# First chunk of the RWKV stage: a set-up product moved between engines, and filler matmuls on TensorE

A Trainium2 kernel in raw Bass, reviewed for correctness before it was run.

## The reference

~~~python
import jax
import jax.numpy as jnp
from jax import lax
import numpy as np
D_MODEL = 1024
BATCH = 1
SEQ = 512
DEPTH = 2
N_MIXERS = 2
N_ATTN_LAYERS = (DEPTH + 1) // 2
N_RWKV_LAYERS = DEPTH // 2
HEAD_DIM = 64
N_HEADS = D_MODEL // HEAD_DIM
N_META = 16
BLOCK = 128
D_FF = ((-(-8 * D_MODEL // 3)) + 255) // 256 * 256
DECAY_LORA = max(32, int(round(1.8 * D_MODEL ** 0.5 / 32)) * 32)
AAA_LORA = max(32, int(round(1.8 * D_MODEL ** 0.5 / 32)) * 32)
MV_LORA = max(32, int(round(1.3 * D_MODEL ** 0.5 / 32)) * 32)
GATE_LORA = max(32, int(round(0.6 * D_MODEL ** 0.8 / 32)) * 32)
RMS_EPS = 1e-6
GN_EPS = 64e-5
L2_EPS = 1e-12
kernel_name = 'hybrid_stickbreak_rwkv7_block'
def rms_norm(x, g):
    xf = x.astype(jnp.float32)
    y = xf * lax.rsqrt(jnp.mean(xf * xf, axis=-1, keepdims=True) + RMS_EPS)
    return (y * g.astype(jnp.float32)).astype(x.dtype)
def swiglu(h, w_in, w_out):
    gate, up = jnp.split(jnp.einsum('btd,df->btf', h, w_in), 2, axis=-1)
    return jnp.einsum('btf,fd->btd', jax.nn.silu(gate) * up, w_out)
def stick_breaking_attention(h, w_qkv, w_o):
    B, T, D = h.shape
    q, k, v = jnp.split(jnp.einsum('btd,de->bte', h, w_qkv), 3, axis=-1)
    pad = (-N_META) % BLOCK
    tail = (-(T + pad)) % BLOCK
    Tp = T + pad + tail
    def heads(u):
        u = u.reshape(B, T, N_HEADS, HEAD_DIM).transpose(0, 2, 1, 3)
        return jnp.pad(u, ((0, 0), (0, 0), (pad, tail), (0, 0)))
    qh, kh, vh = heads(q), heads(k), heads(v)
    scale = HEAD_DIM ** -0.5
    outs = []
    for blk in range(Tp // BLOCK):
        L = (blk + 1) * BLOCK
        qb = qh[:, :, blk * BLOCK:L]
        kb = kh[:, :, :L]
        vb = vh[:, :, :L]
        z = jnp.einsum('bhtd,bhsd->bhts', qb, kb).astype(jnp.float32) * scale
        t_idx = blk * BLOCK + jnp.arange(BLOCK)
        s_idx = jnp.arange(L)
        mask = (s_idx[None, :] < t_idx[:, None]) & (s_idx[None, :] >= pad)
        log_beta = jax.nn.log_sigmoid(z)
        log_rest = jnp.where(mask, jax.nn.log_sigmoid(-z), 0.0)
        later = lax.cumsum(log_rest, axis=3, reverse=True) - log_rest
        att = jnp.where(mask, jnp.exp(log_beta + later), 0.0)
        outs.append(jnp.einsum('bhts,bhsd->bhtd', att.astype(vb.dtype), vb))
    o = jnp.concatenate(outs, axis=2)[:, :, pad:pad + T]
    o = o.transpose(0, 2, 1, 3).reshape(B, T, D)
    return jnp.einsum('btd,de->bte', o, w_o), v
def rwkv7_time_mix(h, v_first, mu, w_rkv, w_o, w0, w1, w2, a0, a1, a2, v0, v1, v2,
                   g1, g2, k_k, k_a, r_k, ln_x_w, ln_x_b):
    B, T, D = h.shape
    xx = jnp.pad(h, ((0, 0), (1, 0), (0, 0)))[:, :-1] - h
    xs = h[None] + xx[None] * mu[:, None, None, :]
    rkv = jnp.einsum('nbtd,nde->nbte', xs[:3], w_rkv)
    r, k, v = rkv[0], rkv[1], rkv[2]
    xv, xw, xa, xg = xs[2], xs[3], xs[4], xs[5]
    w_log = -jax.nn.softplus(-(w0 + jnp.einsum('btl,ld->btd', jnp.tanh(xw @ w1), w2)).astype(jnp.float32)) - 0.5
    decay = jnp.exp(-jnp.exp(w_log))
    v = v + (v_first - v) * jax.nn.sigmoid(v0 + (xv @ v1) @ v2)
    a = jax.nn.sigmoid(a0 + (xa @ a1) @ a2)
    g = jax.nn.sigmoid(xg @ g1) @ g2
    def hs(u):
        return u.astype(jnp.float32).reshape(B, T, N_HEADS, HEAD_DIM)
    kk = hs(k * k_k)
    kk = kk / jnp.maximum(jnp.sqrt(jnp.sum(kk * kk, axis=-1, keepdims=True)), L2_EPS)
    k = k * (1.0 + (a - 1.0) * k_a)
    r_h, k_h, v_h, a_h, w_h = hs(r), hs(k), hs(v), hs(a), hs(decay)
    def step(S, inp):
        r_t, w_t, k_t, v_t, a_t, b_t = inp
        sa = jnp.einsum('bhij,bhj->bhi', S, a_t)
        S = (S * w_t[:, :, None, :] + sa[..., None] * b_t[:, :, None, :]
             + v_t[..., None] * k_t[:, :, None, :])
        return S, jnp.einsum('bhij,bhj->bhi', S, r_t)
    seq_in = tuple(u.transpose(1, 0, 2, 3) for u in (r_h, w_h, k_h, v_h, -kk, kk * a_h))
    S0 = jnp.zeros((B, N_HEADS, HEAD_DIM, HEAD_DIM), jnp.float32)
    _, y = lax.scan(step, S0, seq_in)
    y = y.transpose(1, 0, 2, 3)
    mean = jnp.mean(y, axis=-1, keepdims=True)
    var = jnp.mean(jnp.square(y - mean), axis=-1, keepdims=True)
    y = ((y - mean) * lax.rsqrt(var + GN_EPS) * ln_x_w.astype(jnp.float32).reshape(N_HEADS, HEAD_DIM)
         + ln_x_b.astype(jnp.float32).reshape(N_HEADS, HEAD_DIM))
    bonus = jnp.sum(r_h * k_h * r_k.astype(jnp.float32), axis=-1, keepdims=True) * v_h
    y = (y + bonus).reshape(B, T, D).astype(h.dtype)
    return jnp.einsum('btd,de->bte', y * g, w_o)
def setup_inputs(seed: int = 0) -> dict:
    key = jax.random.key(seed)
    ks = jax.random.split(key, 32)
    D, H, N, F = D_MODEL, N_HEADS, HEAD_DIM, D_FF
    NA, NR = N_ATTN_LAYERS, N_RWKV_LAYERS
    def nrm(k, shape, scale):
        return jax.random.normal(k, shape, jnp.float32) * scale
    return {
        'x': nrm(ks[0], (BATCH, SEQ, D), 1.0),
        'meta_tokens': nrm(ks[1], (N_META, D), 1.0),
        'attn_norm': 1.0 + nrm(ks[2], (NA, D), 0.05),
        'w_qkv': nrm(ks[3], (NA, D, 3 * D), D ** -0.5),
        'w_o_attn': nrm(ks[4], (NA, D, D), D ** -0.5),
        'rwkv_norm': 1.0 + nrm(ks[5], (NR, D), 0.05),
        'rwkv_mu': jax.random.uniform(ks[6], (NR, 6, D), jnp.float32),
        'w_rkv': nrm(ks[7], (NR, 3, D, D), D ** -0.5),
        'w_o_rwkv': nrm(ks[8], (NR, D, D), D ** -0.5),
        'w0': jax.random.uniform(ks[9], (NR, D), jnp.float32, minval=-6.5, maxval=-1.5),
        'w1': nrm(ks[10], (NR, D, DECAY_LORA), D ** -0.5),
        'w2': nrm(ks[11], (NR, DECAY_LORA, D), DECAY_LORA ** -0.5),
        'a0': nrm(ks[12], (NR, D), 0.1),
        'a1': nrm(ks[13], (NR, D, AAA_LORA), D ** -0.5),
        'a2': nrm(ks[14], (NR, AAA_LORA, D), AAA_LORA ** -0.5),
        'v0': 1.0 + nrm(ks[15], (NR, D), 0.1),
        'v1': nrm(ks[16], (NR, D, MV_LORA), D ** -0.5),
        'v2': nrm(ks[17], (NR, MV_LORA, D), MV_LORA ** -0.5),
        'g1': nrm(ks[18], (NR, D, GATE_LORA), D ** -0.5),
        'g2': nrm(ks[19], (NR, GATE_LORA, D), GATE_LORA ** -0.5),
        'k_k': 0.85 + nrm(ks[20], (NR, D), 0.05),
        'k_a': 1.0 + nrm(ks[21], (NR, D), 0.05),
        'r_k': nrm(ks[22], (NR, H, N), 0.1),
        'ln_x_w': 1.0 + nrm(ks[23], (NR, D), 0.05),
        'ln_x_b': nrm(ks[24], (NR, D), 0.01),
        'ffn_norm': 1.0 + nrm(ks[25], (DEPTH, D), 0.05),
        'w_ffn_in': nrm(ks[26], (DEPTH, D, 2 * F), D ** -0.5),
        'w_ffn_out': nrm(ks[27], (DEPTH, F, D), F ** -0.5),
        'final_norm': 1.0 + nrm(ks[28], (D,), 0.05),
    }
def reference(x, meta_tokens, attn_norm, w_qkv, w_o_attn, rwkv_norm, rwkv_mu, w_rkv, w_o_rwkv,
              w0, w1, w2, a0, a1, a2, v0, v1, v2, g1, g2, k_k, k_a, r_k, ln_x_w, ln_x_b,
              ffn_norm, w_ffn_in, w_ffn_out, final_norm):
    B = x.shape[0]
    meta = jnp.broadcast_to(meta_tokens[None].astype(x.dtype), (B, N_META, D_MODEL))
    h = jnp.concatenate([meta, x], axis=1)
    v_first = None
    for i in range(DEPTH):
        j = i // N_MIXERS
        if i % N_MIXERS == 0:
            mix, v_layer = stick_breaking_attention(rms_norm(h, attn_norm[j]), w_qkv[j], w_o_attn[j])
            if v_first is None:
                v_first = v_layer
        else:
            mix = rwkv7_time_mix(rms_norm(h, rwkv_norm[j]), v_first, rwkv_mu[j], w_rkv[j], w_o_rwkv[j],
                                 w0[j], w1[j], w2[j], a0[j], a1[j], a2[j], v0[j], v1[j], v2[j],
                                 g1[j], g2[j], k_k[j], k_a[j], r_k[j], ln_x_w[j], ln_x_b[j])
        h = h + mix
        h = h + swiglu(rms_norm(h, ffn_norm[i]), w_ffn_in[i], w_ffn_out[i])
    return rms_norm(h[:, N_META:], final_norm)
_drawn_inputs = setup_inputs
def setup_inputs(seed=0):
    import zlib
    import numpy as np
    out = dict(_drawn_inputs(seed))
    spreads = {}
    factors = {'w1': 2.951,
     'w2': 2.902,
     'a0': 3.776,
     'v0': 72.452,
     'k_k': 2.712,
     'ln_x_w': 2.853,
     'ln_x_b': 8.0,
     'v1': 2.739,
     'v2': 2.753}
    for name, (base, spread) in spreads.items():
        noise = np.random.default_rng([zlib.crc32(name.encode()), seed]).standard_normal(out[name].shape)
        drawn = base * np.exp(spread * noise) if base else spread * noise
        out[name] = jnp.asarray(drawn.astype(out[name].dtype))
    for name, factor in factors.items():
        out[name] = (out[name] * factor).astype(out[name].dtype)
    return out
~~~

## The kernel before

This version passed the check below.

Parts that the change does not touch are left out, as marked.

~~~python
import math
import concourse.bass as bass
from concourse import mybir
from concourse.alu_op_type import AluOpType as ALU
from contextlib import ExitStack
F32 = mybir.dt.float32
F32R = mybir.dt.float32r
BF16 = mybir.dt.bfloat16
ACT = mybir.ActivationFunctionType
ds = bass.ds
P = 128
D = 1024
T = 528
META = 16
SEQ = T - META
KT = D // P
HALF = T // 2
DFF = 2816
FT = DFF // P
FHALF = FT // 2
H = 16
HD = 64
RMS_EPS = 1e-6
GN_EPS = 64e-5
MASKED = -1.0e30
GROUPS = SEQ // P
C = 64
CHUNKS = -(-T // C)
TP = CHUNKS * C
PAD = TP - T
DECAY = -math.exp(-0.5)
LEVELS = 6
LORA = {'w': ('w1', 'w2', 64), 'a': ('a1', 'a2', 64), 'v': ('v1', 'v2', 32)}
G_PARTS, G_REST = (slice(0, 128), slice(128, 160)), 32
SBUF_END = 229344
INPUTS = ['x', 'meta_tokens', 'attn_norm', 'w_qkv', 'w_o_attn', 'rwkv_norm', 'rwkv_mu', 'w_rkv', 'w_o_rwkv',
          'w0', 'w1', 'w2', 'a0', 'a1', 'a2', 'v0', 'v1', 'v2', 'g1', 'g2', 'k_k', 'k_a', 'r_k', 'ln_x_w', 'ln_x_b',
          'ffn_norm', 'w_ffn_in', 'w_ffn_out', 'final_norm']
VECTORS = [('attn_norm', 0), ('rwkv_norm', 0), ('mu', 0), ('mu', 1), ('mu', 2), ('mu', 3), ('mu', 4), ('mu', 5),
           ('w0', 0), ('a0', 0), ('v0', 0), ('k_k', 0), ('k_a', 0), ('r_k', 0), ('ln_x_w', 0), ('ln_x_b', 0),
           ('ffn_norm', 0), ('ffn_norm', 1), ('final_norm', 0)]
HALVES = 32
class State:
    pass
class Counter:
    def __init__(self, nc, ctx, name, start=0):
        self.h = ctx.enter_context(nc.semaphore(name))
# ... lines 48 to 50 left out
def setup(nc, d, ctx):
# ... lines 52 to 54 left out
    k.sb = lambda name, shape, dt=F32: ctx.enter_context(nc.sbuf_tensor(name, shape, dt))
# ... lines 56 to 71 left out
    k.psg = ctx.enter_context(nc.psum_tensor("psg", [P, 4, 512], F32))
    k.psx = ctx.enter_context(nc.psum_tensor("psx", [P, 4, 512], F32))
# ... lines 74 to 85 left out
    k.res_kept = nc.dram_tensor("res_kept", [P, KT, T], F32).ap()
# ... lines 87 to 120 left out
PIECES = [(0, 0, 512, 0, META), (1, 0, 400, 1, 128), (1, 400, 32, 0, 0), (2, 0, 272, 2, 256), (2, 272, 144, 3, 384),
          (2, 416, 16, 4, 512)]
BANK_AT = [0, 512, 944]
SCORES = 1376
NEAR = [(slice(0, 1), 512, slice(0, 512)), (slice(1, 3), 432, slice(512, SCORES))]
EXP_MAX = 40.0
PAIRS = H // 2
ROWS_AHEAD = 3
ATT_UNITS = 3 * PAIRS
# ... lines 130 to 132 left out
class Attention:
# ... lines 134 to 148 left out
    def memory(self):
# ... lines 150 to 152 left out
        b.o_hi, b.o_lo = (area.tile(f"o_{n}", [P, KT, T], F32R) for n in ("hi", "lo"))
        b.o_end = area.at
        b.tok = area.tile("tok", [P, 5, D])
        b.rows = area.tile("rows", [P, 2, P])
        b.sq = [area.tile(f"x_sq{q}", [P, T]) for q in range(2)]
        b.acc = area.tile("x_acc", [P, T])
        b.q, b.kk, b.v = area.tile("q_pair", [P, T]), area.tile("k_pair", [P, 5 * P]), area.tile("v_pair", [P, T])
        b.vtok = area.tile("vtok", [P, 5, P])
        b.work = [area.tile(f"cst{n}", [P, P]) for n in range(3)]
        b.neg = area.tile("neg", [P, 2, P], BF16)
        b.ident_b = area.tile("ident_b", [P, P], BF16)
        b.tri, b.minus = (area.tile(n, [P, P], F32R) for n in ("tri", "minus"))
        b.rest = [area.tile(f"rest{n}", [P, SCORES]) for n in range(2)]
        b.rest_hi, b.rest_lo = ([area.tile(f"rest_{x}{n}", [P, SCORES], F32R) for n in range(2)] for x in ("hi", "lo"))
        b.sum_hi, b.sum_lo = ([area.tile(f"sum_{x}{n}", [P, SCORES - 512], F32R) for n in range(2)] for x in ("hi", "lo"))
# ... lines 168 to 646 left out
MLP_UNITS = KT + 2 * (2 * FHALF + KT)
MLP_FIRST_UNITS = MLP_UNITS + KT
class Mlp:
# ... lines 650 to 979 left out
    def tensor(self, pe, b):
        k, nc = self.k, self.k.nc
        def begin(i):
# ... lines 983 to 985 left out
            return u
        def products(i, rows, x_hi, x_lo, count, spans=None):
            return unit_products(k, pe, self.u0 + i, rows, spans or self.spans, x_hi, x_lo, 0, count - 1)
        for m in range(KT):
            if m < 2:
# ... lines 991 to 1038 left out
        if self.tail:
            self.tail_turn(pe, b, KT - 1)
            self.tail_sums(pe, b)
    def part(self, pe, i, t, x_hi, x_lo, count, c):
        k, (at, size) = self.k, self.spans[c]
        j = (self.u0 + i) % 2
        hi, lo = x_hi[:, t, at:at + size], x_lo[:, t, at:at + size]
        for n, (w, x) in enumerate(((k.w_hi[j], hi), (k.w_hi[j], lo), (k.w_lo[j], hi))):
            done = k.nc.tensor.matmul(self.bank(i, c), w[:, t, :], x, start=t == 0 and n == 0,
                                      stop=t == count - 1 and n == 2)
        return done
    def run(self, b, out=None):
# ... lines 1051 to 1086 left out
def mlp_first(k, att, wo, stages, nxt, r):
# ... lines 1088 to 1092 left out
    b.mid_hi, b.mid_lo = (mids.tile(f"mid_{p}", [P, FHALF, T], F32R) for p in ("hi", "lo"))
    b.gate, b.sig, b.up, b.acc = (rows.tile(n, [P, T]) for n in ("gate", "sig", "up", "acc"))
    b.sq = [rows.tile(f"row_sq{q}", [P, T]) for q in range(2)]
    Mlp(k, 0, wo, stages, nxt, att).run(b)
def mlp_last(k, wo, stages, out, r):
# ... lines 1098 to 1110 left out
    b.rs4 = late.tile("rs4", [P, GROUPS])
    b.tok = late.tile("tok_out", [P, GROUPS, D])
    Mlp(k, 1, wo, stages, None, Output(k, r)).run(b, out)
def build_program(nc, d, out):
    with ExitStack() as ctx:
        k = setup(nc, d, ctx)
        k.v_first = nc.dram_tensor("v_first", [P, KT, T], F32).ap()
# ... lines 1118 to 1159 left out
AHEAD = 8
V2, W2, G1, A1, A2 = 2, 11, 14, 20, 22
V_UNITS = (0, 1, 3, 4, 5, 6, 7, 8)
K_UNITS = (9, 10, 12, 13, 16, 17, 18, 19)
R_UNITS = (21, 23, 24, 25, 26, 27, 28, 29)
FRONT_UNITS = 30
MIX_V, MIX_W, MIX_K, MIX_G, MIX_A, MIX_R = (KT * n for n in range(6))
class Front:
# ... lines 1168 to 1315 left out
    def sync(self, sp):
        k, r = self.k, self.r
        for i in range(2, FRONT_UNITS):
# ... lines 1319 to 1323 left out
            if i == 3:
                sp.wait_ge(self.rs_r.h, 2)
                sp.dma_start(r.kk_in[:, :, PAD:TP], k.v_first).then_inc(self.vf_in.h, 16)
                sp.dma_start(k.res_kept, k.res[:]).then_inc(self.spilled.h, 16)
    def scalar(self, act):
# ... lines 1329 to 1362 left out
        def k_evict(m):
            act.wait_ge(self.v_step.h, 3 * m + 3)
            evict(r.kk_in, K_UNITS, m)
        def square(m):
            if m >= 2:
                act.wait_ge(self.sums_d.h, m - 1)
            self.wait_freed(act, K_UNITS[m] if m else W2)
            nc.scalar.activation(r.sq[m % 2][:].rearrange("p (a b) -> p a b", a=2), real(r.kk_in, m), ACT.Square,
                                 scale=vcol(k, 'k_k')(m))
            nc.scalar.activation(r.sq_hi[m % 2][:].rearrange("p (a b) -> p a b", a=2), real(r.kk_in, m), ACT.Square,
                                 scale=vcol(k, 'k_k')(m)).then_inc(self.sq_r.h, 1)
        def key_scale(m):
# ... lines 1375 to 1483 left out
        self.wait_freed(act, G1 + 1)
        nc.scalar.activation(r.ghid_hi[:], r.ghid[:], ACT.Copy).then_inc(self.gh_hi.h, 1)
        r_evict(1)
        self.weights_hi(act, 26)
# ... lines 1488 to 1502 left out
        nc.scalar.activation(r.ch.w_ext[:, :, 1:C + 1], r.gs[:, :, 0:C], ACT.Exp, scale=DECAY)
        nc.scalar.activation(r.ch.w_inv[:], r.gs[:, :, 0:C], ACT.Exp, scale=-DECAY).then_inc(r.ch.exps.h, 1)
        r_evict(6)
        r_evict(7)
    def vector(self, dve):
# ... lines 1508 to 1515 left out
        def v_evict(m):
            first, out = r.kk_in[:, m, PAD:TP], r.vv[:, m, PAD:TP]
            self.wait_freed(dve, V_UNITS[m] if m else V2)
            nc.vector.tensor_tensor(first, first, out, ALU.subtract).then_inc(self.v_step.h, 1)
# ... lines 1520 to 1530 left out
        def key_unit(m):
            dve.wait_ge(self.spread_d.h, m + 1)
            nc.vector.scalar_tensor_tensor(real(r.xn, m), real(r.kk_in, m), vcol(k, 'k_k')(m),
                                           k.psx[:, 2 * (m % 2):2 * (m % 2) + 2, 0:HALF], ALU.mult,
                                           ALU.mult).then_inc(self.kk_r.h, 1)
            dve.wait_ge(self.ka_r.h, m + 1)
            nc.vector.tensor_tensor(real(r.kk_in, m), real(r.kk_in, m), r.ka[m % 2].rearrange("p (a b) -> p a b", a=2),
                                    ALU.mult).then_inc(self.kk_r.h, 1)
        def square_low(m):
# ... lines 1540 to 1632 left out
        nc.vector.tensor_scalar(r.n16[:].rearrange("p (a b) -> p a b", a=2), k.psx[0:2 * HALVES, 0:2, 0:HALF], 1e-24,
                                None, ALU.max).then_inc(self.norm_r.h, 1)
        self.weights_lo(dve, 23)
        running(4)
        running(5)
        self.weights_lo(dve, 24)
        dve.wait_ge(self.norm_r.h, 2)
        nc.vector.reciprocal(r.n16[:], r.n16[:]).then_inc(self.norm_r.h, 1)
        self.weights_lo(dve, 25)
        low = slice(HALVES, 2 * HALVES)
        dve.wait_ge(self.norm_r.h, 4)
        nc.vector.tensor_tensor(r.n_split[low, :], r.n16[low, :], r.n_split[low, :].bitcast(F32),
                                ALU.subtract).then_inc(self.norm_r.h, 1)
        running(6)
        running(7)
        self.weights_lo(dve, 26)
        dve.wait_ge(self.gh_hi.h, 1)
        nc.vector.tensor_tensor(r.ghid_lo, r.ghid[:, 0, :], r.ghid_hi[:, 0, :].bitcast(F32), ALU.subtract)
        for at in (G_REST, 3 * G_REST):
            part = slice(at, at + G_REST)
            nc.vector.tensor_tensor(r.ghid_hi[part, 1, :], r.ghid[part, 1, :], r.ghid_hi[part, 1, :].bitcast(F32), ALU.subtract)
        key_unit(0)
        key_unit(1)
        self.weights_lo(dve, 27)
        key_unit(2)
        key_unit(3)
        self.weights_lo(dve, 28)
        key_unit(4)
        key_unit(5)
        self.weights_lo(dve, 29)
        key_unit(6)
        key_unit(7)
        nc.vector.memset(r.ch.w_ext[:, :, 0:1], 1.0).then_inc(self.v_step.h, 1)
        dve.wait_ge(self.v_step.h, 3 * KT + 1)
        dve.wait_ge(r.ch.exps.h, 1)
        dve.wait_ge(self.pads_r.h, 6)
        dve.wait_ge(self.kk_r.h, 2 * KT)
        nc.vector.tensor_tensor(r.ch.ar0[:, :, 0, :], r.xn[:, :, 0:C], r.ch.w_ext[:, :, 0:C], ALU.mult)
    def gpsimd(self, pool):
        k, r, nc = self.k, self.r, self.k.nc
        n = VECTORS.index(('k_a', 0))
        at = VECTORS.index(('mu', 0))
        nc.gpsimd.tensor_scalar(r.omu[:], k.vec[:, at:at + 6, :], -1.0, 1.0, ALU.mult, ALU.add).then_inc(self.const_r.h, 1)
        nc.gpsimd.tensor_scalar(r.omka[:], k.vec[:, n, :], -1.0, 1.0, ALU.mult, ALU.add)
        nc.gpsimd.memset(r.heads[:], 0.0).then_inc(k.pads.h, 1)
        pool.wait_ge(k.pads.h, 1)
        nc.gpsimd.memset(r.heads[0:HD, 0:HD], 1.0)
        nc.gpsimd.memset(r.heads[HD:P, HD:P], 1.0).then_inc(k.pads.h, 1)
        pool.wait_ge(k.pads.h, 2)
        pick, put = r.pick_raw, r.put_raw
        nc.gpsimd.memset(pick[:], 1.0).then_inc(k.pads.h, 1)
        nc.gpsimd.memset(put[:], 1.0).then_inc(k.pads.h, 1)
        pool.wait_ge(k.pads.h, 4)
        n = 4
        for part in (slice(0, HALVES), slice(HALVES, 2 * HALVES)):
            for base, sign in ((0, 1), (HD - 1, -1)):
                nc.gpsimd.affine_select(out=pick[:, :, part], in_=pick[:, :, part], compare_op=ALU.is_ge, fill=0.0, base=base,
                                        pattern=[[2 * HD * sign, KT], [-HD * sign, HALVES]],
                                        channel_multiplier=sign).then_inc(k.pads.h, 1)
                pool.wait_ge(k.pads.h, n + 1)
                nc.gpsimd.affine_select(out=put[part], in_=put[part], compare_op=ALU.is_ge, fill=0.0, base=base,
                                        pattern=[[2 * HD * sign, KT], [sign, P]],
                                        channel_multiplier=-HD * sign).then_inc(k.pads.h, 1)
                pool.wait_ge(k.pads.h, n + 2)
                n += 2
        nc.gpsimd.tensor_copy(r.pick[:], pick[:]).then_inc(k.pads.h, 1)
        nc.gpsimd.tensor_copy(r.put[:], put[:]).then_inc(k.pads.h, 1)
        chunk_masks(k, r.ch, pool)
        pool.wait_ge(self.rs_r.h, 1)
        nc.gpsimd.memset(r.xn[:, :, 0:1], 0.0).then_inc(self.pads_r.h, 1)
        pool.wait_ge(self.rs_r.h, 2)
        nc.gpsimd.memset(r.reset[:], 1.0).then_inc(k.pads.h, 1)
        pool.wait_ge(k.pads.h, 15)
        nc.gpsimd.memset(r.reset[:].rearrange("p (c t) -> p c t", t=C)[:, :, 0:1], 0.0)
        for t in (r.aa, r.vv, r.kk_in, r.gs):
            if t is r.gs:
                pool.wait_ge(self.small_d.h, 1)
            nc.gpsimd.memset(t[:, :, 0:PAD], 0.0).then_inc(self.pads_r.h, 1)
        pool.wait_ge(self.mix_r.h, 7 * KT)
        nc.gpsimd.memset(r.xn[:, :, 0:PAD], 0.0).then_inc(self.pads_r.h, 1)
        for m in range(KT):
            pool.wait_ge(self.kk_r.h, 2 * m + 1)
            pool.wait_ge(self.ka_r.h, m + 1)
            done = nc.gpsimd.tensor_tensor(r.aa[:, m, PAD:TP], r.aa[:, m, PAD:TP], r.xn[:, m, PAD:TP], ALU.mult)
        done.then_inc(k.pads.h, 1)
        pool.wait_ge(k.pads.h, 16)
        pool.wait_ge(r.ch.exps.h, 1)
        pool.wait_ge(self.sums_d.h, KT)
        pool.wait_ge(self.kk_r.h, 2 * KT)
        nc.gpsimd.tensor_tensor(r.ch.bk[:, :, 0, :], r.aa[:, :, 0:C], r.ch.w_inv[:], ALU.mult)
        nc.gpsimd.tensor_tensor(r.ch.bk[:, :, 1, :], r.kk_in[:, :, 0:C], r.ch.w_inv[:], ALU.mult)
    def tensor(self, pe, second_sums):
        k, r, nc = self.k, self.r, self.k.nc
        def begin(i):
            u = self.u0 + i
            pe.wait_ge(k.lo_ready[u % 2].h, u // 2 + 1)
            pe.wait_ge(k.psum_free[u % 2].h, u // 2 + 1)
            return u % 2
        def row_products(i, n, c, beside=None, each=3):
            j, t = (self.u0 + i) % 2, n % KT
            hi, lo = self.dest(n)
            at, size = self.spans(n)[c]
            for a, (w, x) in enumerate(((k.w_hi[j], hi), (k.w_hi[j], lo), (k.w_lo[j], hi))):
                done = nc.tensor.matmul(k.psg[:, 2 * j + c, 0:size], w[:, t, :], x[:, at:at + size],
                                        start=t == 0 and a == 0, stop=t == KT - 1 and a == 2)
                if beside is not None and a % each == each - 1:
                    beside()
            if t == KT - 1 and c == len(self.spans(n)) - 1:
                done.then_inc(k.unit_done[j].h, 1)
        def unit(i, first):
            begin(i)
            for c in range(len(self.spans(first))):
                for t in range(KT):
                    row_products(i, first + t, c)
        def unit_by_rows(i, first):
            begin(i)
            for t in range(KT):
                self.wait_low(pe, first + t)
                for c in range(len(self.spans(first))):
                    row_products(i, first + t, c)
        def second_begin(i):
            u = self.u0 + i
            pe.wait_ge(k.lo_ready[u % 2].h, u // 2 + 1)
            pe.sem_inc(k.psum_free[u % 2].h, 1)
        def second_row(i, which, m):
            j = (self.u0 + i) % 2
            s = KT * which + m
            if s >= 2:
                pe.wait_ge(self.turn_r.h, s - 1)
# ... lines 1762 to 1863 left out
        unit(R_UNITS[2], MIX_R)
        unit(R_UNITS[3], MIX_R)
        spread(0, 1)
        unit(R_UNITS[4], MIX_R)
        spread(2, 3)
        unit(R_UNITS[5], MIX_R)
        spread(4, 5)
        unit(R_UNITS[6], MIX_R)
        spread(6, 7)
        unit(R_UNITS[7], MIX_R)
def chunk_masks(k, ch, pool):
    nc = k.nc
    fills = [(ch.incl, 1.0), (ch.strict, 1.0), (ch.eye, 0.0), (ch.first_t, 1.0), (ch.first_s, 1.0)]
    fills += [(e, 1.0) for e in ch.cross]
    for t, value in fills:
        nc.gpsimd.memset(t[:], value).then_inc(ch.mk.h, 1)
    n = len(fills)
    pool.wait_ge(ch.mk.h, n)
    for hp in range(2):
        rows = slice(C * hp, C * hp + C)
        steps = [(ch.incl[rows, :], ALU.is_ge, 0.0, 0, [[1, C]], -1),
                 (ch.strict[rows, :], ALU.is_gt, 0.0, 0, [[1, C]], -1),
                 (ch.eye[rows, :], ALU.not_equal, 1.0, 0, [[1, C]], -1),
                 (ch.first_t[rows, :], ALU.is_equal, 0.0, 0, [[-2, C // 2]], 1),
                 (ch.first_s[rows, :], ALU.is_equal, 0.0, -1, [[-2, C // 2]], 1)]
        for e, mask in enumerate(ch.cross):
            w = 2 ** (e + 1)
            view = mask[rows, :].rearrange("p (g w) -> p g w", w=w)
            steps.append((view, ALU.is_ge, 0.0, 0, [[-2 * w, C // (2 * w)], [0, w]], 1))
            steps.append((view, ALU.is_ge, 0.0, w - 1, [[2 * w, C // (2 * w)], [0, w]], -1))
        for view, op, fill, base, pattern, by in steps:
            nc.gpsimd.affine_select(out=view, in_=view, compare_op=op, fill=fill, base=base, pattern=pattern,
                                    channel_multiplier=by).then_inc(ch.mk.h, 1)
            n += 1
            pool.wait_ge(ch.mk.h, n)
BELOW = ('bkt0', 'low', 'wt', 'quarter', 'vc', 'uv0', 'arm0', 'xt0', 'xt1', 'av0', 'av1', 'w_inv', 'w_end0', 'w_end1')
SPENT = ('ar1', 'uv1', 'arm1', 'bkt1', 'akm', 'xs')
HC = C // 2
def block_cols(t, w, odd):
    return t.rearrange("p (g two w) -> p g two w", two=2, w=w)[:, :, odd, :]
def block_cols_of_pairs(t, w, odd):
    return t.rearrange("p m (g two w) -> p m g two w", two=2, w=w)[:, :, :, odd, :]
def chunk_stage(k, r, g2, wo):
    nc = k.nc
    with ExitStack() as tmp:
        below, spent, above = Area(nc, k.low_base, k.w_base), Area(nc, k.w_base, k.high_base), Area(nc, r.first_end, r.kept)
        def sb(name, shape, dt=F32):
            return (below if name in BELOW else spent if name in SPENT else above).tile(name, shape, dt)
        ch = r.ch
        ch.state = sb("state", [P, KT, C])
        ar, bkt = [ch.ar0, sb("ar1", [P, KT, 2, C])], [sb(f"bkt{q}", [P, KT, 2, C]) for q in range(2)]
        uv, arm = ([sb(f"{n}{q}", [P, H, C]) for q in range(2)] for n in ("uv", "arm"))
        xt, av = ([sb(f"{n}{q}", [P, KT, C]) for q in range(2)] for n in ("xt", "av"))
        w_end = [sb(f"w_end{q}", [P, KT, 1]) for q in range(2)]
        bk, akm = ch.bk, sb("akm", [P, H, C])
        low, xs, wt = (sb(n, [P, KT, C]) for n in ("low", "xs", "wt"))
        vc = sb("vc", [P, KT, 2, C])
        quarter = sb("quarter", [P, KT, HC])
        half_unit = KT * C // P
        turned = [k.raw[n // 2][:, (n % 2) * half_unit:(n % 2 + 1) * half_unit, :].rearrange("p a (b c) -> p (a b) c", c=C)
                  for n in range(4)]
        exps = ch.exps
        (vc_r, wend_r, ar_r, bk_r, lps, low_r, tb_d, bkt_r, tv_d, uvv_r, quad, arm_r, av_d, av_r, eye_r, xt_r, xs_r,
         x_step, t_d, t_r, quarter_r, dx_d, w_d, wt_r, u_d, u_r, y_d, y_r, s_d, s_step, state_r, settled, ones_r, zero_r) = (
            k.sem("c_" + n) for n in (
                "vcopied", "w_end", "ar", "bk", "lproduct", "low", "bk_turned", "bkt", "v_turned", "uv_v", "quad",
                "arm", "av_done", "av", "eye", "xt", "xs", "x_step", "t_done", "t", "quarter", "dx", "w_done", "w", "u_done",
                "u", "y_done", "y", "s_done", "s_step", "state", "settled", "first_set", "zeroed"))
        bank = [k.psg[:, n, :].rearrange("p (m c) -> p m c", c=C) for n in range(4)]
        bank += [k.psx[:, n, :].rearrange("p (m c) -> p m c", c=C) for n in range(4)]
        a_ps, l_ps, wy_ps, s_ps = bank[1], bank[3], bank[3], bank[6]
        dt_ps, dx_ps, t_ps = (k.psg[:, n, 0:KT * HC].rearrange("p (m c) -> p m c", c=HC) for n in range(3))
        first_s_ps, first_t_ps = (k.psx[:, n, 0:KT * HC].rearrange("p (m c) -> p m c", c=HC) for n in (2, 3))
        pair_ps, u_ps = k.psx[:, 0:2, :], k.psx[:, 2:4, :]
        heads = [(h, h // 2, slice(HD * (h % 2), HD * (h % 2) + HD)) for h in range(H)]
        def across(rows):
            return slice(P - C - rows.start, P - rows.start)
# ... lines 1941 to 1965 left out
        with nc.Block() as block:
# ... lines 1967 to 1978 left out
            def _(act):
                def decays(n):
                    nc.scalar.activation(ch.w_ext[:, :, 1:C + 1], chunk(r.gs, n), ACT.Exp, scale=DECAY)
                    nc.scalar.activation(ch.w_inv[:], chunk(r.gs, n), ACT.Exp, scale=-DECAY).then_inc(exps.h, 1)
                def copy_v(n):
                    nc.scalar.activation(vc[:, :, 1, :], chunk(r.vv, n), ACT.Copy).then_inc(vc_r.h, 1)
# ... lines 1985 to 2043 left out
            def _(pool):
                def products(n):
                    pool.wait_ge(exps.h, n + 1)
                    if n:
                        pool.wait_ge(quad.h, 2 * n)
                    nc.gpsimd.tensor_tensor(bk[:, :, 0, :], chunk(r.aa, n), ch.w_inv[:], ALU.mult)
                    nc.gpsimd.tensor_tensor(bk[:, :, 1, :], chunk(r.kk_in, n), ch.w_inv[:], ALU.mult).then_inc(bk_r.h, 1)
                def step(c, q, chain, prep, ahead):
                    if ahead:
# ... lines 2053 to 2153 left out
                        next_xt(n, p, 0)
                        next_xs(n, 0)
                        next_t(n, 1)
                        next_xt(n, p, 1)
                        next_xs(n, 1)
                        keys(n, 0)
                        next_t(n, 2)
                        reads(n, p, 0)
                        if c == -1:
                            products(n + 1, q)
                        next_xt(n, p, 2)
                        next_xs(n, 2)
                        if levels_of(n) == levels:
                            next_t(n, 3)
                        keys(n, 1)
                        if levels_of(n) == levels:
                            next_xt(n, p, 3)
                            next_xs(n, 3)
                        reads(n, p, 1)
                    if chain and prep:
                        dve.wait_ge(s_d.h, c + 1)
                        nc.vector.tensor_tensor(ch.state[:], ch.state[:], s_ps, ALU.add).then_inc(s_step.h, 1)
                        dve.wait_ge(s_step.h, c + 1)
                        dve.wait_ge(wend_r.h, c + 1)
                        nc.vector.tensor_tensor(ch.state[:], ch.state[:], w_end[q][:].broadcast_to([P, KT, C]),
                                                ALU.mult).then_inc(state_r.h, 1)
                    if ahead and c >= 0:
                        products(n + 1, q)
                    if prep and levels_of(n) == levels:
                        next_xt(n, p, levels - 1)
                products(0, 0)
                dve.wait_ge(zero_r.h, len(turned) + 1)
                steps(dve, step)
            @block.tensor
            def _(pe):
                mm = nc.tensor.matmul
                def settle():
                    pe.sem_inc(settled.h, 1)
                def l_products(n, p):
                    if n:
                        pe.wait_ge(ar_r.h, n)
                        pe.wait_ge(bk_r.h, n)
                    if n > 1:
                        if n > 2:
                            pe.wait_ge(y_r.h, n - 2)
                        pe.wait_ge(s_step.h, n - 1)
                        pe.wait_ge(gate_r.h, n - 1)
                    settle()
                    for m in range(KT):
                        for h, _, rows in heads[2 * m:2 * m + 2]:
                            mm(first_t_ps[rows, m, :], bk[rows, m, 0, :], block_cols(ar[p][rows, m, 0, :], 1, 1)
                               .rearrange("p g w -> p (g w)"), start=True, stop=True)
                        for h, _, rows in heads[2 * m:2 * m + 2]:
                            mm(first_s_ps[across(rows), m, :], ar[p][rows, m, 0, :], block_cols(bk[rows, m, 0, :], 1, 0)
                               .rearrange("p g w -> p (g w)"), start=True, stop=True)
                        for h, _, rows in heads[2 * m:2 * m + 2]:
                            last = mm(l_ps[rows, m, :], ar[p][rows, m, 0, :], bk[rows, m, 0, :], start=True, stop=True)
                    last.then_inc(lps.h, 1)
                def turn_bk(n):
                    if n:
                        pe.wait_ge(arm_r.h, 2 * n)
                    for m in range(KT):
                        last = nc.tensor.transpose(pair_ps[:, m // 4, (m % 4) * P:(m % 4) * P + P],
                                                   bk[:, m, :, :].rearrange("p a c -> p (a c)"), k.ident[:])
                    last.then_inc(tb_d.h, 1)
                def turn_v(n):
                    pe.wait_ge(vc_r.h, n + 1)
                    pe.wait_ge(bkt_r.h, n + 1)
                    settle()
                    for m in range(KT):
                        last = nc.tensor.transpose(pair_ps[:, m // 4, (m % 4) * P:(m % 4) * P + P],
                                                   vc[:, m, :, :].rearrange("p a c -> p (a c)"), k.ident[:])
                    last.then_inc(tv_d.h, 1)
                def quads(n, p, half, parts=(0, 1)):
                    if half == 0 and parts[0] == 0:
                        pe.wait_ge(uvv_r.h, n + 1)
                    elif half == 1 and parts[0] == 0:
# ... lines 2231 to 2233 left out
                    for h, m, rows in heads[first:first + len(parts) * KT // 2]:
                        last = mm(pair_ps[:, h % 2, (m % 4) * P:(m % 4) * P + size],
                                  bk[rows, m, :, :].rearrange("p a c -> p (a c)"),
                                  ar[p][rows, m, :, :].rearrange("p a c -> p (a c)")[:, 0:size], start=True, stop=True)
                    if parts[-1] == 1:
# ... lines 2239 to 2304 left out
                    pe.wait_ge(wt_r.h, c + 1)
                    settle()
                    for h, m, rows in heads:
                        last = mm(u_ps[0:C, h % 2, m * C:m * C + C], xt[q][rows, m, :], wt[rows, m, :], start=True,
                                  stop=True)
                    last.then_inc(u_d.h, 1)
                def y_state_product(c, q, m, rows):
                    mm(wy_ps[rows, m, :], ch.state[rows, m, :], ar[q][rows, m, 1, :], start=m == 0, stop=True,
                       skip_group_check=True)
                def chain_y(c, q):
                    pe.wait_ge(u_r.h, c + 1)
                    for h, m, rows in heads:
                        last = mm(wy_ps[rows, m, :], uv[q][:, at(h), :], arm[q][:, at(h), :], start=False, stop=True,
                                  skip_group_check=True)
                    last.then_inc(y_d.h, 1)
                def chain_s(c, q):
                    if c == 0:
                        pe.wait_ge(u_r.h, 1)
                    for h, m, rows in heads:
                        last = mm(s_ps[rows, m, :], bkt[q][:].rearrange("p m a c -> p m (a c)")[:, m, rows],
                                  uv[q][:, at(h), :], start=True, stop=True)
                    last.then_inc(s_d.h, 1)
                def gate(m, j):
                    if m == 0 and j == 0:
                        pe.wait_ge(g_split.h, 2)
                    if j == 1:
                        mm(gate_ps, r.g_hi[:, 1, m, :], r.ghid_hi[:, 1, META:T], start=False, stop=True,
                           skip_group_check=True).then_inc(gate_d.h, 1)
                        return
                    for a, (w, x) in enumerate(((r.g_hi[:, 0], r.ghid_hi[:, 0]), (r.g_hi[:, 0], r.ghid_lo), (r.g_lo, r.ghid_hi[:, 0]))):
                        mm(gate_ps, w[:, m, :], x[:, META:T], start=a == 0, stop=False, skip_group_check=True)
                def step(c, q, chain, prep, ahead):
                    n, p = c + 1, 1 - q
                    w = (lambda m, rows: w_product(c, q, m, rows)) if c > 0 else None
                    y_state = (lambda m, rows: y_state_product(c, q, m, rows)) if c > 0 else None
                    if prep:
                        l_products(n, p)
                        turn_bk(n)
                    if c > 0:
                        begin_w(c, prep)
                    if prep:
                        times_x(n, p, 0, w)
                        turn_v(n)
                        x_times(n, 0)
                    else:
                        for h, m, rows in heads:
                            w(m, rows)
                    if chain:
                        if not prep:
                            pe.wait_ge(gate_r.h, KT)
                        chain_u(c, q)
                    if prep:
                        times_x(n, p, 1, y_state)
                        quads(n, p, 0, (0,))
                        x_times(n, 1)
                        quads(n, p, 0, (1,))
                        times_x(n, p, 2)
                    else:
                        for h, m, rows in heads:
                            y_state(m, rows)
                    if c > 0:
                        chain_y(c, q)
                    if prep:
                        x_times(n, 2)
                        if levels_of(n) == levels:
                            quads(n, p, 1, (0,))
                            times_x(n, p, 3)
                            quads(n, p, 1, (1,))
                            x_times(n, 3)
                        else:
                            quads(n, p, 1)
                    if chain and prep:
                        chain_s(c, q)
                        gate(c, 0)
                        gate(c, 1)
                    if prep:
                        if levels_of(n) == levels:
                            times_x(n, p, levels - 1)
                        a_v(n, p)
                        if levels_of(n) == levels:
                            x_times(n, levels - 1)
                steps(pe, step)
def rwkv_arrays(k):
    names = ('r', 'k', 'v', 'w', 'a', 'g')
    r = State()
    r.mus = {n: vcol(k, 'mu', i) for i, n in enumerate(names)}
    r.heads, r.omka, r.omu = k.heads, k.omka, k.omu
    r.ch = State()
    r.ch.mk = k.sem("chunk_masks")
    r.ch.incl, r.ch.strict, r.ch.eye, r.ch.first_t, r.ch.first_s, r.ch.cross = (
        k.incl, k.strict, k.eye, k.first_t, k.first_s, k.cross)
    area = Area(k.nc, k.high_base, SBUF_END)
    r.base = area.at = -(-area.at // 32) * 32
    r.gs, r.aa, r.rr, r.xn, r.vv, r.kk_in = (area.tile(n, [P, KT, TP]) for n in ("gs", "aa", "rr", "xn", "vv", "kk_in"))
    r.free = area.at
    first = Area(k.nc, r.free, SBUF_END)
    r.ch.exps = k.sem("c_exps")
    r.ch.w_ext, r.ch.w_inv = first.tile("w_ext", [P, KT, C + 1]), first.tile("w_inv", [P, KT, C])
    r.ch.bk, r.ch.ar0 = first.tile("bk", [P, KT, 2, C]), first.tile("ar0", [P, KT, 2, C])
    r.first_end = first.at
    r.tmp = [r.aa[:, q, PAD:TP] for q in range(AHEAD)]
    hid_base = -(-area.at // 32) * 32
    r.hid = area.tile("hid", [P, T])
    r.reset = area.tile("reset", [P, TP])
    r.sq_base = -(-area.at // 32) * 32
    r.sq = [area.tile(f"kk_sq{q}", [P, T]) for q in range(2)]
    n_base = -(-area.at // 32) * 32
    r.n16 = area.tile("key_norm", [2 * HALVES, T])
    r.sq_hi, r.sq_lo = ([k.nc.alloc_sbuf_tensor_at(f"kk_sq_{n}{q}", [P, T], F32R, offset=at) for q, at in enumerate(bases)]
                        for n, bases in (("hi", (hid_base, n_base)), ("lo", (r.sq_base, r.sq_base + 4 * T))))
    r.n_split = k.nc.alloc_sbuf_tensor_at("key_norm_split", [2 * HALVES, T], F32R, offset=r.sq_base)
    r.put_base = area.at
    r.put_raw = area.tile("put_raw", [2 * HALVES, KT, P])
    r.put = k.nc.alloc_sbuf_tensor_at("put", [2 * HALVES, KT, P], F32R, offset=-(-r.put_base // 32) * 32)
    r.pick_raw = k.nc.alloc_sbuf_tensor_at("pick_raw", [P, KT, 2 * HALVES], F32, offset=k.pick_base)
    kept = Area(k.nc, area.at, SBUF_END)
    r.ghid = kept.tile("ghid", [P, 2, T])
    r.kept = kept.at - 8 * T
    r.ghid_hi = k.nc.alloc_sbuf_tensor_at("ghid_hi", [P, 2, T], F32R, offset=-(-kept.at // 32) * 32)
    r.hid_s = kept.tile("hid_s", [P, T], F32R)
    r.ghid_lo = k.nc.alloc_sbuf_tensor_at("ghid_lo", [P, T], F32R, offset=r.kept)[:]
    late = Area(k.nc, kept.at, SBUF_END)
    unit = 4 * KT * P
    r.small_raw = [late.tile("v1_raw", [P, KT, 32]), late.tile("w1_raw", [P, KT, C])]
# ... lines 2429 to 2444 left out
class Output:
    def __init__(self, k, r):
# ... lines 2447 to 2449 left out
        self.bon, self.fin = ([late.tile(f"{n}{q}", [P, SEQ])[:] for q in range(2)] for n in ("bonus", "fin"))
# ... lines 2451 to 2478 left out
    def vector(self, dve):
        k, r, nc = self.k, self.r, self.k.nc
        lnw, lnb, rk = vcol(k, 'ln_x_w'), vcol(k, 'ln_x_b'), vcol(k, 'r_k')
        def product(m):
            if m >= 2:
                dve.wait_ge(self.sums_d.h, m - 1)
            nc.vector.scalar_tensor_tensor(self.prod[m % 2], r.rr[:, m, self.late], rk(m), r.kk_in[:, m, self.late], ALU.mult,
                                           ALU.mult).then_inc(self.prod_r.h, 1)
        def finish(m):
# ... lines 2488 to 2556 left out
def kernel(**inputs):
# ... lines 2558 to 2562 left out
    for name in INPUTS:
        a = np.ascontiguousarray(inputs[name])
        arrays[f"in_{name}_dram"] = a
        d[name] = nc.dram_tensor(f"in_{name}_dram", a.shape, mybir.dt.from_np(a.dtype), kind="ExternalInput").ap()
    out = nc.dram_tensor("out_0_dram", (1, SEQ, D), F32, kind="ExternalOutput").ap()
# ... lines 2568 to 2571 left out
~~~

## The change

The change shortens the start of the chunked RWKV stage. One of chunk 0's two key-side products, `bk[:, :, 1, :]`, moves from GpSimd to VectorE at the end of the front stage, so the two products run side by side. While chunk 0 is prepared and TensorE mostly waits for other engines, `keep(count)` issues filler matmuls from `ghid_hi` into unused columns of two PSUM banks. The array then stays busy and its clock stays up for the chunks that follow.

~~~diff
--- before.py
+++ after.py
@@ -1667,8 +1667,9 @@
         dve.wait_ge(r.ch.exps.h, 1)
         dve.wait_ge(self.pads_r.h, 6)
         dve.wait_ge(self.kk_r.h, 2 * KT)
         nc.vector.tensor_tensor(r.ch.ar0[:, :, 0, :], r.xn[:, :, 0:C], r.ch.w_ext[:, :, 0:C], ALU.mult)
+        nc.vector.tensor_tensor(r.ch.bk[:, :, 1, :], r.kk_in[:, :, 0:C], r.ch.w_inv[:], ALU.mult)
     def gpsimd(self, pool):
         k, r, nc = self.k, self.r, self.k.nc
         n = VECTORS.index(('k_a', 0))
         at = VECTORS.index(('mu', 0))
@@ -1719,9 +1720,8 @@
         pool.wait_ge(r.ch.exps.h, 1)
         pool.wait_ge(self.sums_d.h, KT)
         pool.wait_ge(self.kk_r.h, 2 * KT)
         nc.gpsimd.tensor_tensor(r.ch.bk[:, :, 0, :], r.aa[:, :, 0:C], r.ch.w_inv[:], ALU.mult)
-        nc.gpsimd.tensor_tensor(r.ch.bk[:, :, 1, :], r.kk_in[:, :, 0:C], r.ch.w_inv[:], ALU.mult)
     def tensor(self, pe, second_sums):
         k, r, nc = self.k, self.r, self.k.nc
         def begin(i):
             u = self.u0 + i
@@ -1898,8 +1898,9 @@
             pool.wait_ge(ch.mk.h, n)
 BELOW = ('bkt0', 'low', 'wt', 'quarter', 'vc', 'uv0', 'arm0', 'xt0', 'xt1', 'av0', 'av1', 'w_inv', 'w_end0', 'w_end1')
 SPENT = ('ar1', 'uv1', 'arm1', 'bkt1', 'akm', 'xs')
 HC = C // 2
+HALF_BANK = 256
 def block_cols(t, w, odd):
     return t.rearrange("p (g two w) -> p g two w", two=2, w=w)[:, :, odd, :]
 def block_cols_of_pairs(t, w, odd):
     return t.rearrange("p m (g two w) -> p m g two w", two=2, w=w)[:, :, :, odd, :]
@@ -2188,8 +2189,12 @@
             def _(pe):
                 mm = nc.tensor.matmul
                 def settle():
                     pe.sem_inc(settled.h, 1)
+                def keep(count):
+                    for i in range(count):
+                        mm(k.psg[:, 2 * (i % 2), HALF_BANK:2 * HALF_BANK], r.ghid_hi[:, 0, 0:P],
+                           r.ghid_hi[:, 0, HALF_BANK:2 * HALF_BANK], start=True, stop=True)
                 def l_products(n, p):
                     if n:
                         pe.wait_ge(ar_r.h, n)
                         pe.wait_ge(bk_r.h, n)
@@ -2339,14 +2344,20 @@
                     y_state = (lambda m, rows: y_state_product(c, q, m, rows)) if c > 0 else None
                     if prep:
                         l_products(n, p)
                         turn_bk(n)
+                        if c < 0:
+                            keep(8)
                     if c > 0:
                         begin_w(c, prep)
                     if prep:
                         times_x(n, p, 0, w)
                         turn_v(n)
+                        if c < 0:
+                            keep(4)
                         x_times(n, 0)
+                        if c < 0:
+                            keep(8)
                     else:
                         for h, m, rows in heads:
                             w(m, rows)
                     if chain:
@@ -2355,33 +2366,42 @@
                         chain_u(c, q)
                     if prep:
                         times_x(n, p, 1, y_state)
                         quads(n, p, 0, (0,))
+                        if c < 0:
+                            keep(4)
                         x_times(n, 1)
+                        if c < 0:
+                            keep(4)
                         quads(n, p, 0, (1,))
                         times_x(n, p, 2)
                     else:
                         for h, m, rows in heads:
                             y_state(m, rows)
                     if c > 0:
                         chain_y(c, q)
                     if prep:
+                        if c < 0:
+                            keep(6)
                         x_times(n, 2)
                         if levels_of(n) == levels:
                             quads(n, p, 1, (0,))
                             times_x(n, p, 3)
                             quads(n, p, 1, (1,))
                             x_times(n, 3)
                         else:
                             quads(n, p, 1)
+                            keep(10)
                     if chain and prep:
                         chain_s(c, q)
                         gate(c, 0)
                         gate(c, 1)
                     if prep:
                         if levels_of(n) == levels:
                             times_x(n, p, levels - 1)
                         a_v(n, p)
+                        if c < 0:
+                            keep(8)
                         if levels_of(n) == levels:
                             x_times(n, levels - 1)
                 steps(pe, step)
 def rwkv_arrays(k):
~~~

## The check

The check is the build for the chip, then a run in the instruction-level simulator with its race detector on. The run must end, and the outputs must be finite and agree with the reference within bounds. The ways it can end:

A. it passes
B. a data race: two accesses to the same memory (SBUF, PSUM or DRAM) that nothing orders, a PSUM bank conflict among them
C. a semaphore race: a wait that different increments can meet, or an increment or clear that is not ordered with a wait and can change what the wait sees
D. deadlock or hang: instructions wait on each other for ever, whether the build finds the cycle, the simulator stops, or the run times out
E. NaN or inf turns up in an output or on the way
F. wrong values: finite, but they differ from the reference by more than the check allows
G. a read of memory that was never written or still holds another tile's data, or an access out of bounds
H. the build refuses the kernel: no space, an operand or instruction that the hardware rules do not allow, or a check of the builder such as low-precision accumulation
I. the chip stops the program with an error

## The review, before the run

**Moved product, inputs.** VectorE now writes `bk[:, :, 1, :]` from `kk_in` and `w_inv`.
- `w_inv` comes from ScalarE with the only front-stage `exps` increment. `dve.wait_ge(r.ch.exps.h, 1)` covers it.
- The `kk_in` pads are the fourth `pads_r` increment (the first `xn` column, `aa`, `vv`, `kk_in`, `gs`, then the `xn` pads). The wait is for 6.
- The real columns of `kk_in` come from `key_unit`, two `kk_r` increments for each of 8 rows. The wait is for `2 * KT` = 16.

**Moved product, aliased memory.** Offsets are from `r.free`.
- `w_ext` is 0–2080, `w_inv` 2080–4128, `bk` 4128–8224 and `ar0` 8224–12320.
- `bk` lies over `reset` (2112–4416), both `sq`/`sq_lo` buffers (4416–8640) and `n_split` (4416–6528).
- `reset` is written by GpSimd before later `pads_r` increments. The running scans that use it are ordered before this product: the last one raises `scan_r`, ScalarE waits for that before its `exps` increment, and VectorE waits for `exps`.
- `n_split` feeds the TensorE spreads, and `key_unit(7)` waits for `spread_d` 8.
- `sq_lo` is read by the sums. Those precede the spreads on TensorE and produce the `psx` values that VectorE reads into `n16`. The dropped `sums_d` wait is therefore implied.

**Two engines inside `bk`.** GpSimd keeps half 0 and VectorE takes half 1; the halves interleave but share no byte. The old version already ran such a pair. The DMA into `kk_in[:, :, PAD:TP]` and the pad memset of `kk_in` both follow only `rs_r` 2, and that version passed.

**Into the next stage.** `l_products(0)` has no wait, so the block boundary carries this data, as it already did for `ar0` and `bk`. `bk_r` and `ar_r` counts are unchanged.

**Filler operands.** `ghid_hi` is written whole by the ScalarE copy. It sits near 19072, above the chunk stage's `above` area, which ends at `r.kept` = 14848. It stays live for `gate`. The shapes are 128×128 against 128×256 in F32R, with 256 fp32 output columns. No wait is added, so no deadlock is introduced. `keep(10)` runs only for the short chunk 0.

**Filler outputs: the least trusted place.** `keep` writes `k.psg[:, 2 * (i % 2), HALF_BANK:2 * HALF_BANK]`, which is columns 256–511 of banks 0 and 2 on all 128 partitions. `dt_ps` and `t_ps` occupy columns 0–255 of those same banks. No bytes are shared, and complete groups with `start=True` leave the lower data alone. But the bank and all four quadrants are shared.

The Trainium skill, in "PSUM — Partial Sum Buffer", says that a TensorE write and another engine's read in one bank and quadrant collide even at disjoint columns, and that the pair needs a semaphore.

Following `step(-1)`, the names and semaphores suggest that `times_x` fills `t_ps` (bank 2) for `next_t`. They suggest that `x_times` fills `dt_ps` and `dx_ps` (banks 0 and 1) for `next_xt` and `next_xs`. The bodies of `times_x` and `x_times` are not shown. Under any assignment, one of the two must fill bank 0 or 2.
- `x_times(n, 0)` is followed directly by `keep(8)`: four writes to bank 0 and four to bank 2, with no wait on `next_xt`.
- `times_x(n, p, 0, w)` is followed by `turn_v(n)` and `keep(4)`. `turn_v` waits for `vc_r` and `bkt_r`, which concern `vc` and `pair_ps` rather than the read of `t_ps`. The wait that would protect that read belongs to `x_times`, after the filler.
- `keep(4)` after `x_times(n, 1)` and `keep(6)` after `times_x(n, p, 2)` repeat the pattern.

These overlaps are real in time. A 256-column matmul takes about 107 ns warm and 213 ns cold, so `keep(8)` lasts roughly 0.9–1.7 µs. The evacuation starts as soon as TensorE signals.

The first `keep(8)`, after `turn_bk`, is harmless because neither bank has a reader yet. `settle()` only increments a semaphore and makes TensorE wait for no reader.

**What remains open.** If conflicts are judged by bytes alone, the untouched upper halves make this safe and the kernel passes. The rest of the stage separates concurrent writers and readers by whole banks, which argues against that.

Chances: A 0.29, B 0.60, C 0.02, D 0.01, E 0.02, F 0.02, G 0.02, H 0.01, I 0.01.
Forecast: B

## The result

The version failed with a data race.

~~~text
PsumBankConflict: PSUM bank conflict (core 0): DVE READ(psg) and the earlier PE WRITE(psg) both use PSUM bank 2, partitions 0-31, and nothing orders them: the earlier instruction is PE instruction #6713 and engine DVE is only synchronized with PE instructions through #6701. Two engines may not access one 2048-byte PSUM bank within the same 32-partition quadrant at the same time, reads included and whether or not their bytes overlap (here partitions 0-127 on PE and 0-127 on DVE): the bank is one single-ported RAM per partition and the hardware does not arbitrate. On trn2 the NEFF runs to completion and NRT reports TRAINIUM_NC_ERROR_TYPE_PSUM_COLLISION (NRT_EXEC_COMPLETED_WITH_ERR, code 1004), a colliding read can return corrupted data and a colliding Activation or DVE write is mostly dropped; measured for every pairing of a PE write, an Activation read or write and a DVE read or write in one block, clean across quadrants and across banks. Order the two with a semaphore wait, or put them on different banks. (neuron-cc's scheduler fences such pairs, in a pass concourse does not run; Tile serializes the accesses to each PSUM bank.)
Prior Instruction I-11594 :  PE Matmult out=[dt.float32@psg_set+1280:[[2048, 128], [1, 256]]] in=[dt.float32r@ghid_hi_101_set+256:[[1056, 128], [1, 256]], dt.float32r@ghid_hi_101_set:[[1056, 128], [1, 128]]] start_tensor_calc=True stop_tensor_calc=True tile_size=(128, 128) tile_position=(0, 0) 
Current Instruction I-11091 : DVE TensorTensor wait:S[c_t_done]>=1 out=[dt.float32@w_raw0_set+2:[[1408, 128], [4, 128], [1, 2]]] in=[dt.float32@psg_set+1024:[[2048, 128], [1, 256]], dt.float32@cross0_set:[[32, 128], [0, 8], [1, 32]]] op=AluOpType.mult  update:S[c_t]++1
~~~

## The repair

A later version passed the same check. Against the failing version:

~~~diff
--- before.py
+++ after.py
@@ -2184,21 +2184,21 @@
                         next_xt(n, p, levels - 1)
                 products(0, 0)
                 dve.wait_ge(zero_r.h, len(turned) + 1)
                 steps(dve, step)
             @block.tensor
             def _(pe):
                 mm = nc.tensor.matmul
                 def settle():
                     pe.sem_inc(settled.h, 1)
-                def keep(count):
+                def keep(count, bank):
                     for i in range(count):
-                        mm(k.psg[:, 2 * (i % 2), HALF_BANK:2 * HALF_BANK], r.ghid_hi[:, 0, 0:P],
+                        mm(k.psg[:, bank, HALF_BANK:2 * HALF_BANK], r.ghid_hi[:, 0, 0:P],
                            r.ghid_hi[:, 0, HALF_BANK:2 * HALF_BANK], start=True, stop=True)
                 def l_products(n, p):
                     if n:
                         pe.wait_ge(ar_r.h, n)
                         pe.wait_ge(bk_r.h, n)
                     if n > 1:
                         if n > 2:
                             pe.wait_ge(y_r.h, n - 2)
                         pe.wait_ge(s_step.h, n - 1)
@@ -2340,73 +2340,73 @@
                         mm(gate_ps, w[:, m, :], x[:, META:T], start=a == 0, stop=False, skip_group_check=True)
                 def step(c, q, chain, prep, ahead):
                     n, p = c + 1, 1 - q
                     w = (lambda m, rows: w_product(c, q, m, rows)) if c > 0 else None
                     y_state = (lambda m, rows: y_state_product(c, q, m, rows)) if c > 0 else None
                     if prep:
                         l_products(n, p)
                         turn_bk(n)
                         if c < 0:
-                            keep(8)
+                            keep(8, 2)
                     if c > 0:
                         begin_w(c, prep)
                     if prep:
                         times_x(n, p, 0, w)
                         turn_v(n)
                         if c < 0:
-                            keep(4)
+                            keep(4, 0)
                         x_times(n, 0)
                         if c < 0:
-                            keep(8)
+                            keep(8, 2)
                     else:
                         for h, m, rows in heads:
                             w(m, rows)
                     if chain:
                         if not prep:
                             pe.wait_ge(gate_r.h, KT)
                         chain_u(c, q)
                     if prep:
                         times_x(n, p, 1, y_state)
                         quads(n, p, 0, (0,))
                         if c < 0:
-                            keep(4)
+                            keep(4, 0)
                         x_times(n, 1)
                         if c < 0:
-                            keep(4)
+                            keep(4, 2)
                         quads(n, p, 0, (1,))
                         times_x(n, p, 2)
                     else:
                         for h, m, rows in heads:
                             y_state(m, rows)
                     if c > 0:
                         chain_y(c, q)
                     if prep:
                         if c < 0:
-                            keep(6)
+                            keep(6, 0)
                         x_times(n, 2)
                         if levels_of(n) == levels:
                             quads(n, p, 1, (0,))
                             times_x(n, p, 3)
                             quads(n, p, 1, (1,))
                             x_times(n, 3)
                         else:
                             quads(n, p, 1)
-                            keep(10)
+                            keep(10, 2)
                     if chain and prep:
                         chain_s(c, q)
                         gate(c, 0)
                         gate(c, 1)
                     if prep:
                         if levels_of(n) == levels:
                             times_x(n, p, levels - 1)
                         a_v(n, p)
                         if c < 0:
-                            keep(8)
+                            keep(8, 2)
                         if levels_of(n) == levels:
                             x_times(n, levels - 1)
                 steps(pe, step)
 def rwkv_arrays(k):
     names = ('r', 'k', 'v', 'w', 'a', 'g')
     r = State()
     r.mus = {n: vcol(k, 'mu', i) for i, n in enumerate(names)}
     r.heads, r.omka, r.omu = k.heads, k.omka, k.omu
     r.ch = State()
~~~

## Why

**The fault.** The failing `keep` writes `k.psg[:, 2 * (i % 2), HALF_BANK:2 * HALF_BANK]`, so odd fillers write columns 256–511 of bank 2 on all 128 partitions. `t_ps` is `k.psg[:, n, 0:KT * HC]` with n = 2, which is columns 0–255 of the same bank. The bytes are disjoint, but the bank and all four quadrants are shared.

The message shows this pair. A bank holds 512 fp32 columns, so `psg_set+1280` is bank 2 from column 256, and its `ghid_hi` operands mark it as a filler. `psg_set+1024` with 256 elements is the whole of `t_ps`, read by VectorE.

**Why nothing orders them.** The read waits for `S[c_t_done]>=1`, the first increment of `t_d`. That increment can only vouch for TensorE work up to the instruction that carries it, and the tool puts that limit at #6701. The reported filler, #6713, comes later, and `keep` attaches no `then_inc`. On the other side, TensorE does not wait for the read before it issues that filler. `turn_v` waits for `vc_r` and `bkt_r`, and the report shows that these do not order the pair.

**Which filler.** The numbers fit the `keep(4)` after `turn_v(n)` in the c = -1 step. Suppose #6701 is the last matmul of `times_x(n, p, 0, w)` and only transposes and matmuls are numbered. Then the 8 transposes of `turn_v` are #6702–#6709 and the four fillers are #6710–#6713. #6713 has i = 3 and goes to bank 2, as reported. The numbering rule and the body of `times_x` are not printed, so this is a fit and not a proof.

**The repair.** `keep(count, bank)` now names one bank per call.
- `keep(4, 0)` after `turn_v(n)` removes the reported conflict. While VectorE may read `t_ps` in bank 2, the fillers write bank 0.
- `keep(4, 0)` after `times_x(n, p, 1, y_state)` and `quads`, and `keep(6, 0)` after `times_x(n, p, 2)`, do the same for later levels.
- `keep(8, 2)` after `x_times(n, 0)`, `keep(4, 2)` after `x_times(n, 1)` and `keep(10, 2)` after the last `x_times` of the short chunk keep off bank 0, which holds `dt_ps`.
- `keep(8, 2)` after `turn_bk(n)` shows no dependence on the fault. It precedes the first `times_x` and appears to be edited only for the new signature. `keep(8, 2)` after `a_v` keeps bank 2, and no run isolates its effect.

This is a cure and not a silencing. By the pattern of the steps, each burst goes to a bank that has no earlier reader in the step or whose last reader TensorE has already waited for. The waits that establish this are in lines left out, but the later version passed the same check with the race detector on.

**What had nothing to do with it.** The product `bk[:, :, 1, :]` that moved to VectorE is untouched by the repair, and so are the filler counts, the operands and the upper-half column range.

**Not settled.** The message names one conflict. Whether the fillers after `x_times` would also have been reported against reads of bank 0, and whether changing only the call after `turn_v` would pass, was not run.

## On a chip

The fault can do harm on a chip: the Trainium skill, in "PSUM — Partial Sum Buffer", reports measured collisions between a TensorE write and a VectorE read in one bank and quadrant even at disjoint columns, with status 1004 and mostly wrong data for the reader. Here the reader takes `t_ps`, so chunk 0's data could be corrupted. Whether the two overlap in time in this kernel on silicon was not run.

## The review in hindsight

The forecast was right, and so was the cause. The deciding step was to compare banks instead of bytes: columns 256–511 of banks 0 and 2 against `dt_ps` and `t_ps` in columns 0–255. The second step was to see that the waits in `turn_v` concern `vc` and `pair_ps`, so the `keep(4)` after it can meet the read of `t_ps`. The reported bank and reader match that bullet.

One small flaw remains. The duration of `keep(8)` was worked out from bf16 matmul rates, although the operands are F32R; the figure is unsupported and was not needed, since the check asks for ordering and not for overlap in time. The review also listed the filler after `x_times(n, 0)`; the run neither reported nor cleared that site, and the site that fits the instruction numbers is the one after `turn_v`.

## What to carry to other kernels

When filler or warm-up matmuls are added, choose their PSUM target by bank and quadrant; unused columns of a bank that another engine may be reading are not free. A consumer's wait on a semaphore that a matmul or transpose raises covers TensorE work up to the instruction that raised the semaphore to the awaited value, so matmuls added after that increment are unordered against the consumer unless some other wait, on either engine, orders them. For each burst, name the last access to its bank by another engine and the wait that holds TensorE until that access is done, and check that the next such access waits for an increment that the burst's last matmul, or a later matmul, transpose or drain on TensorE, raises. A different bank needs the same check.
